# A change to a kernel

A Trainium2 kernel in Tile. Each change is traced through the code before it is run; then its result is given, and at the end why.

## The inputs

From the reference program:

~~~python
D_MODEL = 1024
BATCH = 1
SEQ = 256
DEPTH = 1
D_MIX = D_MODEL
D_MLSTM = D_MIX // 2
D_DIFF = D_MIX - D_MLSTM
ML_HEADS = 4
ML_HD = D_MLSTM // ML_HEADS
CONV_W = 4
CHUNK = 128
DA_HEADS = 4
DA_VD = D_DIFF // DA_HEADS
DA_QD = DA_VD // 2
Q_BLOCK = 128
REL_BUCKETS = 32
REL_MAX_DIST = 128
N_GROUPS = 4
EXP_PER_GROUP = 8
N_EXPERTS = N_GROUPS * EXP_PER_GROUP
TOP_K_FINE = 2
D_FF_EXP = 512
EPS = 1e-6
SUBLN_EPS = 1e-5
IN_COLS = 3 * D_MLSTM + 3 * D_DIFF
DEPTH_2 = 2
PLE_DIM = 256
D_FF = 2816
ROPE_THETA = 10000.0
RET_THETA = 10000.0
N_NORMS = 7
A_HEADS = 4
A_DK = 128
A_DV = 128
A_CHUNK = 64
B_Q_HEADS = 8
B_KV_HEADS = 2
B_HEAD_DIM = 64
B_WINDOW = 128
B_BLOCK = 128
C_HEADS = 4
C_DK = 256
C_DV = 512
C_CHUNK = 128
N_EVEN = (DEPTH_2 + 1) // 2
N_ODD = DEPTH_2 // 2
A_KW = A_HEADS * A_DK
A_VW = A_HEADS * A_DV
B_QW = B_Q_HEADS * B_HEAD_DIM
B_KW = B_KV_HEADS * B_HEAD_DIM
EVEN_IN = 2 * A_KW + 2 * A_VW + B_QW + 2 * B_KW
EVEN_OUT = A_VW + B_QW
C_KW = C_HEADS * C_DK
def setup_inputs(seed=0):
    out = dict(first_inputs(seed))
    for name, value in second_inputs(seed + 1).items():
        if name != "x":
            out[name + "_2"] = value
    return out
def setup_inputs(seed=0):
    import zlib
    import numpy as np
    out = dict(_drawn_inputs(seed))
    spreads = {}
    factors = {'b_rg': 3.401,
     'b_re': 3.521,
     'hgrn_lb_2': 6.872,
     'conv_b': 5.058,
     'm_norm_g': 3.312,
     'm_skip': 12.664,
     'da_norm_g': 2.976,
     'norm2_g': 2.815}
    for name, (base, spread) in spreads.items():
        noise = np.random.default_rng([zlib.crc32(name.encode()), seed]).standard_normal(out[name].shape)
        drawn = base * np.exp(spread * noise) if base else spread * noise
        out[name] = __import__('jax').numpy.asarray(drawn.astype(out[name].dtype))
    for name, factor in factors.items():
        out[name] = (out[name] * factor).astype(out[name].dtype)
    return out
~~~

## The kernel

This version passes the check below. Parts that the changes do not touch are left out, as marked.

~~~python
import math
from contextlib import ExitStack, contextmanager
import numpy as np
import concourse.bass as bass
import concourse.tile as tile
from concourse import mybir
F32 = mybir.dt.float32
F32R = mybir.dt.float32r
I32 = mybir.dt.int32
U32 = mybir.dt.uint32
AF = mybir.ActivationFunctionType
OP = mybir.AluOpType
AX = mybir.AxisListType.X
PSUM = bass.MemoryType.PSUM
S, D = 256, 1024
NE, EPG, NG, SLOT = 32, 8, 4, 64
# ... lines 17 to 19 left out
RP = 2
# ... lines 21 to 24 left out
P_C0 = P_A + P_E * NE
def _const_tables():
# ... lines 27 to 41 left out
    put("iota64", np.tile(1 + np.arange(SLOT), (128, 1)))
    put("pmod", (1 + p % SLOT)[:, None])
# ... lines 44 to 89 left out
_ROW = [("bmg", 8), ("lqk", 256), ("br", 36), ("onorm", 128), ("sinks", 8), ("ronorm", 512), ("post", D)]
# ... lines 91 to 99 left out
def _layout(i):
# ... lines 101 to 117 left out
    gu = np.stack([eg.reshape(NE, 8, 128, 2, 256), eu.reshape(NE, 8, 128, 2, 256)], axis=4)
    ex = cat([gu.reshape(NE, 8, 128, PW), ed.reshape(NE, 4, 128, PW)], axis=1)
# ... lines 120 to 130 left out
    qb = qb.reshape(D, 8, 64)[:, perm].reshape(D, 512)
    kv = cat([kb, vb], axis=1)
    ob = weo[512:].reshape(8, 64, D)[perm].reshape(512, D)
# ... lines 134 to 150 left out
    W = c(W.reshape(n // RP, RP, 128, PW).transpose(0, 2, 1, 3).reshape(n // RP, 128, RP * PW))
    def col(v):
        return v.reshape(-1, 128).T
    prm = {
# ... lines 155 to 159 left out
        "wr": cat([i["w_re"][0].reshape(D, 32), i["w_rg"][0]], axis=1).reshape(8, 128, 36)
# ... lines 161 to 174 left out
    return {
        "w": W,
        "xt": c(i["x"][0].T.reshape(8, 128, S).transpose(1, 0, 2)),
        "prm": c(cat([prm[k] for k, _ in _PRM], axis=1)),
        "prm2": c(cat([prm2[k] for k, _ in _PRM2], axis=1)),
        "row": c(cat([row[k].reshape(-1) for k, _ in _ROW])[None]),
# ... lines 181 to 190 left out
class Turn:
    def __init__(self, K, gain, nxt, half=False, gate=None):
        self.K, self.g, self.nxt, self.f, self.gate = K, gain, nxt, 4.0 if half else 1.0, gate
        self.z = K.tw.tile([128, 8, S], F32, name="z")
        self.wait, self.adds = [], []
        self.acc = None
    def bank(self, c, y):
        K, nc = self.K, self.K.nc
        n = y.shape[1]
        cs = slice(c, c + n)
        z = self.z[:, cs, :]
        if self.gate is not None:
            nc.scalar.activation(z, y, AF.Sigmoid)
            nc.vector.tensor_tensor(z, z, self.gate[:, cs, :], op=OP.mult)
            self.later(lambda: self.squares(c, z), c + n == 8)
            if c + n == 8:
                for f in self.adds:
                    f()
        else:
            self.squares(c, y)
            self.later(lambda: [nc.scalar.activation(z[:, i, :], y[:, i, :], AF.Copy, scale=self.g[:, c + i:c + i + 1])
                                for i in range(n)], c + n == 8)
# ... lines 213 to 216 left out
    def squares(self, c, y):
        K, nc = self.K, self.K.nc
        n = y.shape[1]
        sq = K.tw.tile([128, S], F32, name="sq7")[:, None, :] if c == 7 else K.tw.tile([128, 2, S], F32, name="sq", bufs=2)[:, :n, :]
        nc.scalar.activation(sq, y, AF.Square)
        if c == 0:
            self.acc = K.tw.tile([128, S], F32, name="zacc")
            (nc.vector if self.gate is None else nc.gpsimd).tensor_tensor(self.acc, sq[:, 0, :], sq[:, 1, :], op=OP.add)
        elif c < 7:
            def add(eng):
                for i in range(n):
                    eng.tensor_tensor(self.acc, self.acc, sq[:, i, :], op=OP.add)
            if self.gate is None:
# ... lines 230 to 234 left out
        else:
            self.last = sq[:, 0, :]
    def finish(self):
        K, nc = self.K, self.K.nc
        K.warm(3 if self.gate is None else 12)
        r = K.cols([self.acc, self.last], self.f)
        if self.gate is not None:
# ... lines 242 to 248 left out
        R = K.spread(r)
        if self.gate is not None:
            K.ahead(4)
        K.warm(3)
        def step(c):
            z = self.z[:, c, :]
            nc.vector.tensor_tensor(z, z, R, op=OP.mult)
            if self.gate is None:
# ... lines 257 to 269 left out
class Kern:
# ... lines 271 to 273 left out
    CAP = SLOT
    def __init__(self, ctx, tc, A):
# ... lines 276 to 283 left out
        self.gp = ctx.enter_context(tc.tile_pool(name="glob", bufs=1))
        ctx.enter_context(tc.manual_schedule())
        self.X = Halves(self.gp)
        self.acc = self.gp.tile([128, S], F32, name="acc")
# ... lines 288 to 322 left out
    def slot(self, r):
        return r[0].tile([128, RP * PW], F32, name=r[2])
    def load(self, eng=None):
# ... lines 326 to 328 left out
        for q in range(len(self.rings) - 1 if i < P_C0 // RP else 0, -1, -1):
# ... lines 330 to 348 left out
    def raw(self):
        if not self.pieces:
            t, self.cur = self.ring.pop(0)
            self.pieces = [t[:, i * PW:(i + 1) * PW] for i in range(RP)]
# ... lines 353 to 387 left out
    def nap(n):
        for _ in range(n):
            yield
    def pump(self, n=None):
        for _ in range(min(n or self.PUMP, len(self.side))):
# ... lines 393 to 430 left out
    def run(self, gen):
        for _ in gen:
# ... lines 433 to 449 left out
    def xT_tiles(self):
        if self.xw is None:
            return [self.slot(self.rings[2]).rearrange("p (c s) -> p c s", c=8).bitcast(F32R) for _ in range(2)]
        return (self.xw.tile([128, 8, S], F32R, name="xh"), self.xw.tile([128, 8, S], F32R, name="xl"))
    def cols(self, accs, f=1.0, eps=1e-6, vr=None):
        nc = self.nc
        p = self.bank()
        for t in range(2):
            for i, a in enumerate(accs):
                self.mm(p[:, t:t + 1], a[:, t * 128:(t + 1) * 128], self.k["ones"][:, 0:1],
                        start=i == 0, stop=i == len(accs) - 1)
        v, r = vr or [self.tw.tile([128, 2], F32, name=n, bufs=2) for n in ("cv", "cr")]
        nc.vector.tensor_scalar(v, p[:, :2], f / D, f * eps, op0=OP.mult, op1=OP.add)
        nc.gpsimd.tensor_tensor(r, v, self.k["mhalf"][:, :2], op=OP.pow)
        return r
# ... lines 465 to 471 left out
    def prepare(self, gain, norm=True, step=None, more={}):
        nc, X = self.nc, self.X
        hi, lo = self.xT = self.xT_tiles()
        def low(c):
            if gain is None:
                nc.vector.tensor_tensor(lo[:, c, :], X[:, c, :], hi[:, c, :].bitcast(F32), op=OP.subtract)
            else:
                nc.vector.scalar_tensor_tensor(lo[:, c, :], X[:, c, :], gain[:, c:c + 1], hi[:, c, :].bitcast(F32),
                                               op0=OP.mult, op1=OP.subtract)
        def squares(c):
            if c == 0:
                nc.scalar.activation(self.acc, X[:, c, :], AF.Square)
# ... lines 484 to 486 left out
            nc.gpsimd.tensor_tensor(self.acc, self.acc, q, op=OP.add)
        for c in range(8):
# ... lines 489 to 493 left out
            if c:
                low(c - 1)
            if c in more and self.left:
                self.split(more[c])
        low(7)
        if 8 in more and self.left:
            self.split()
    def warm(self, n):
        p = self.bank()
        for _ in range(n):
            self.mm(p, self.zero[:, :128], self.zero, start=True, stop=True)
    def begin(self, side=4):
        b = [self.bank() for _ in range(2)]
        w = [self.take() for _ in range(4)]
# ... lines 508 to 511 left out
        for i0 in range(0, 4, side):
# ... lines 513 to 515 left out
            for c in range(8):
                if c == 7 and i0 + side == 4 and not self.norm:
                    self.r = self.cols([self.acc])
# ... lines 519 to 536 left out
    def reach(self):
        R = self.tw.tile([128, S], F32, name="R")
# ... lines 539 to 545 left out
    def out(self, n):
        b = [self.bank() for _ in range(n)]
# ... lines 548 to 568 left out
    def bank(self):
        return self.ps.tile([128, 512], F32, name="pb")
    def block1(self):
        nc, tc, A = self.nc, self.tc, self.A
        with ExitStack() as cx:
            self.xw = None
            self.tw = cx.enter_context(tc.tile_pool(name="twA", bufs=1))
# ... lines 576 to 578 left out
            dp = cx.enter_context(tc.tile_pool(name="dramA", bufs=1, space=bass.MemoryType.DRAM))
# ... lines 580 to 598 left out
            mqk = t4([128, D], "a")
# ... lines 600 to 627 left out
            bd = dp.tile([4, 128 * 384], F32, name="bd")
# ... lines 629 to 632 left out
            wk = cw.enter_context(tc.tile_pool(name="wkA", bufs=2, side="right"))
# ... lines 634 to 637 left out
            def conv(h, pc):
                acc = cact[:, h, :]
                w = pr["convw"][:, 4 * h:4 * h + 4]
                nc.vector.tensor_scalar(acc, pc[:, :S], w[:, 3:4], pr["convb"][:, h:h + 1], op0=OP.mult, op1=OP.add)
                for j in (2, 1, 0):
                    o = 3 - j
                    nc.vector.scalar_tensor_tensor(acc[:, o:], pc[:, :S - o], w[:, j:j + 1], acc[:, o:],
                                                   op0=OP.mult, op1=OP.add)
                return acc
# ... lines 647 to 727 left out
            def mheads(hs, v, mT, hn, mv):
                for h in hs:
# ... lines 730 to 741 left out
                    wt = wk.tile([128, 384], F32, name="wt")
                    yield
                    nc.vector.scalar_tensor_tensor(wt, p[:, :384], 128.0 ** -0.5, e, op0=OP.mult, op1=OP.mult)
                    yield
                    p = bank()
                    self.mm(p[:, 0:129], wt[:, :128], vtok[:, 0, h, :], start=True, stop=True)
                    self.mm(p[:, 256:385], wt[:, 128:256], vtok[:, 0, h, :], start=True, stop=False)
                    self.mm(p[:, 256:385], wt[:, 256:384], vtok[:, 1, h, :], start=False, stop=True)
# ... lines 750 to 862 left out
            pvm = [bank() for _ in range(2)]
# ... lines 864 to 876 left out
            zs = self.sq
# ... lines 878 to 901 left out
                ready.add(h)
                if h == 0:
                    self.side.append(heads((0, 2)))
                if h == 1:
                    self.side.append(heads((1, 3)))
            pvd = [bank() for _ in range(2)]
            self.run(self.tok(pvd, xT, 512))
            for t in range(2):
                nc.vector.tensor_scalar(vd[:, t, :], pvd[t], rc[:, t:t + 1], None, op0=OP.mult)
            ready.add("v")
            pz = []
            for hh in (0, 2):
                p = bank()
                for h in (hh, hh + 1):
                    self.feat(p[:, (h - hh) * S:(h - hh + 1) * S], xT)
                    self.pump()
                pz.append(p)
            self.rings[2][1] = 2
            self.fill()
            for i, p in enumerate(pz):
                o = zs[:, 2 * i:2 * i + 2, :]
                self.scaled(o, two(p), R)
                nc.scalar.activation(o, o, AF.Sigmoid)
            ready.add("z")
            po = self.out(4)
            self.X = Halves(self.gp)
            xr = []
            def reload(tag):
                t = t4([128, 4, S], tag)
                c = 4 * len(xr)
                nc.scalar.dma_start(t, A["xt"][:, c:c + 4, :])
                xr.append(t)
            def close(c, y):
                b = c // 2
                o = self.X[:, 2 * b:2 * b + 2, :]
                nc.vector.tensor_tensor(o, xr[b // 2][:, 2 * (b % 2):2 * (b % 2) + 2, :], y, op=OP.add)
                sq = self.sq[:, 2 * (b % 2):2 * (b % 2) + 2, :]
                nc.scalar.activation(sq, o, AF.Square)
                if b == 0:
                    nc.gpsimd.tensor_tensor(self.acc, sq[:, 0, :], sq[:, 1, :], op=OP.add)
                elif b < 3:
                    for i in range(2):
                        nc.gpsimd.tensor_tensor(self.acc, self.acc, sq[:, i, :], op=OP.add)
                else:
                    nc.vector.tensor_tensor(sq[:, 0, :], sq[:, 0, :], sq[:, 1, :], op=OP.add)
            for c in (4, 5, 6, 7, 0, 1):
                while c not in done:
                    self.pump()
                self.down(po, ym[c] if c < 4 else yd[c - 4], self.piece())
                self.pump()
                if c == 7:
                    reload("a")
            self.drain()
            cw.close()
            self.add_ring(self.cx, 3, "right")
            for _ in range(3):
                self.load(nc.gpsimd)
            reload("c")
            self.ahead(2)
            self.tail(po, [(ym[c], self.take()) for c in (2, 3)], close)
    def ahead_of_experts(self, cx):
        self.cx = cx
        ep = cx.enter_context(self.tc.tile_pool(name="early", bufs=1))
        self.x = ep.tile([128, 2, D], F32, name="x")
        self.sq = ep.tile([128, 4, S], F32, name="sq")
        self.lg = ep.tile([128, 2, 40], F32, name="lg")
        self.vr = [ep.tile([128, 2], F32, name=n) for n in ("rsv", "rs")]
        self.wr, self.br, self.n2 = (ep.tile([128, n], F32, name=f"early{i}") for i, n in enumerate((288, 36, 8)))
    def early_loads(self, pr):
        nc, r = self.nc, self.A["row"]
        a, n = _RA["br"]
        nc.scalar.dma_start(self.br, bass.AP(tensor=r.tensor, offset=r.offset + a, ap=[[0, 128], [1, n]]))
        nc.vector.tensor_copy(self.n2, pr["norm2"])
        nc.gpsimd.memset(self.lg[:, :, 36:], -3e38)
        nc.vector.tensor_tensor(self.wr.rearrange("p (c e) -> p c e", c=8), pr["wr"].rearrange("p (c e) -> p c e", c=8),
                                pr["norm2"][:, :, None].to_broadcast([128, 8, 36]), op=OP.mult)
    def moe(self):
        nc, tc, A, k = self.nc, self.tc, self.A, self.k
        with ExitStack() as cx:
            one = cx.enter_context(tc.tile_pool(name="oneB", bufs=1))
# ... lines 982 to 996 stand in the diff
                sel = sels[g] = wk.tile([128, 2, 4, SLOT], F32R, name="sel")
                xgs[g] = self.x.rearrange("p t (a s) -> p (t a) s", s=S) if g % 2 else xg
                for t in range(2):
                    nc.vector.tensor_tensor(sel[:, t], rk[:, t, 4 * g:4 * g + 4, None].to_broadcast([128, 4, SLOT]),
                                            k["iota64"][:, None, :].to_broadcast([128, 4, SLOT]), op=OP.is_equal)
            with ExitStack() as cr:
                rp = cr.enter_context(tc.tile_pool(name="rt", bufs=1))
                bank = self.bank
                lg, rs = self.lg, self.vr[1]
                pl, tok = [bank() for _ in range(2)], []
                def logits(cs):
                    for c in cs:
                        for t in range(2):
                            self.mm(pl[t][:, :36], self.X[:, c, t * 128:(t + 1) * 128], self.wr[:, 36 * c:36 * c + 36],
                                    start=c == 0, stop=c == 7)
                def rows(c0):
                    for t in range(2):
                        q, cs = bank(), slice(c0 * 128, c0 * 128 + 512)
                        for c in range(4):
                            self.mm(q[:, c * 128:(c + 1) * 128], self.X[:, c0 + c, t * 128:(t + 1) * 128], k["ident"],
                                    start=True, stop=True)
                        nc.scalar.activation(h2[0][:, t, cs], q, AF.Copy)
                        tok.append((t, cs, q))
# ... lines 1020 to 1032 stand in the diff
                ex = rp.tile([128, 2, 2 + NG], F32, name="ex")
                nc.scalar.activation(ex[:, 0, 0:1], self.zero[:, :1].bitcast(F32), AF.Exp)
                nc.gpsimd.tensor_copy(gate[:, :, 32], rs)
                mg = rp.tile([128, 2, 8], F32, name="mg")
                ig = rp.tile([128, 2, 8], U32, name="ig")
                fg = rp.tile([128, 2], F32, name="fg")
                oh = rp.tile([128, 2, NG], F32, name="oh")
                i8 = k["iota8"]
                for t in range(2):
                    nc.vector.max(mg[:, t, :], lg[:, t, 32:])
                for t in range(2):
                    nc.vector.max_index(ig[:, t, :], mg[:, t, :], lg[:, t, 32:])
                nc.vector.tensor_copy(fg, ig[:, :, 0])
                nc.vector.tensor_tensor(oh, i8[:, None, :NG].to_broadcast([128, 2, NG]),
                                        fg[:, :, None].to_broadcast([128, 2, NG]), op=OP.is_equal)
                pd = rp.tile([128, 2, NG, EPG], F32, name="pd")
                le = rp.tile([128, 2, EPG], F32, name="le")
                nc.vector.tensor_tensor(pd, lg[:, :, :32].rearrange("p t (g e) -> p t g e", g=NG),
                                        oh[:, :, :, None].to_broadcast([128, 2, NG, EPG]), op=OP.mult)
                nc.vector.tensor_reduce(le, pd.rearrange("p t g e -> p t e g"), axis=AX, op=OP.add)
                me = rp.tile([128, 2, 8], F32, name="me")
                ie = rp.tile([128, 2, 8], U32, name="ie")
                fe = rp.tile([128, 2, 2], F32, name="fe")
                for t in range(2):
                    nc.vector.max(me[:, t, :], le[:, t, :])
                for t in range(2):
                    nc.vector.max_index(ie[:, t, :], me[:, t, :], le[:, t, :])
                nc.vector.tensor_copy(fe, ie[:, :, :2])
                o1 = rp.tile([128, 2, 2, EPG], F32, name="o1")
                nc.vector.tensor_tensor(o1, i8[:, None, None, :].to_broadcast([128, 2, 2, EPG]),
                                        fe[:, :, :, None].to_broadcast([128, 2, 2, EPG]), op=OP.is_equal)
                a8 = rp.tile([128, 2, EPG], F32, name="a8")
                nc.vector.tensor_tensor(a8, o1[:, :, 0, :], o1[:, :, 1, :], op=OP.add)
                as_ = rp.tile([128, 2, 32], F32, name="as")
                def spot(dst, src):
                    nc.vector.tensor_tensor(dst.rearrange("p t (g e) -> p t g e", g=NG),
                                            src[:, :, None, :].to_broadcast([128, 2, NG, EPG]),
                                            oh[:, :, :, None].to_broadcast([128, 2, NG, EPG]), op=OP.mult)
                spot(as_, a8)
                p = bank()
                self.mm(p[:, 0:32], k["stri"], as_[:, 0, :], start=True, stop=True)
                self.mm(p[:, 32:64], k["ones"], as_[:, 0, :], start=True, stop=False)
                self.mm(p[:, 32:64], k["stri"], as_[:, 1, :], start=False, stop=True)
                pm = bank()
                for t in range(2):
                    self.mm(pm[:1, :32], k["ones"][:, 0:1], as_[:, t, :], start=t == 0, stop=t == 1)
                low(2)
                nc.vector.scalar_tensor_tensor(rk, p[:, :64].rearrange("p (t e) -> p t e", t=2), 1.0, as_,
                                               op0=OP.add, op1=OP.mult)
                m1 = rp.tile([1, 1], F32, name="m1")
# ... lines 1083 to 1088 stand in the diff
                self.warm(6)
                select(0)
                sg = rp.tile([128, 2], F32, name="sg")
                w12 = rp.tile([128, 2, 2], F32, name="w12")
                g8 = rp.tile([128, 2, EPG], F32, name="g8")
                nc.vector.tensor_tensor(ex[:, :, 2:], lg[:, :, 32:36], mg[:, :, 0:1].to_broadcast([128, 2, NG]), op=OP.subtract)
                nc.vector.tensor_tensor(ex[:, :, 0:1], me[:, :, 1:2], me[:, :, 0:1], op=OP.subtract)
                nc.gpsimd.memset(ex[:, :, 1:2], 0.0)
                nc.scalar.activation(ex, ex, AF.Exp)
                low(3)
                nc.vector.tensor_reduce(sg, ex[:, :, 2:], axis=AX, op=OP.add)
                nc.vector.scalar_tensor_tensor(sg, ex[:, :, 0], 1.0, sg, op0=OP.add, op1=OP.mult)
                nc.vector.reciprocal(sg, sg)
                nc.vector.tensor_copy(w12[:, :, 0], sg)
                nc.vector.tensor_tensor(w12[:, :, 1], ex[:, :, 0], sg, op=OP.mult)
                nc.vector.tensor_tensor(o1, o1, w12[:, :, :, None].to_broadcast([128, 2, 2, EPG]), op=OP.mult)
                nc.vector.tensor_tensor(g8, o1[:, :, 0, :], o1[:, :, 1, :], op=OP.add)
# ... lines 1106 to 1113 stand in the diff
                for cc in (c, c + 1):
                    for t in range(2):
                        for q in range(2):
                            self.mm(p[:, (cc - c) * S:(cc - c + 1) * S], h2[q][:, t, cc * 128:(cc + 1) * 128],
                                    sels[g][:, t].rearrange("p a b -> p (a b)"),
                                    start=t == 0 and q == 0, stop=t == 1 and q == 1)
                for cc in (c, c + 1):
                    nc.scalar.activation(xgs[g][:, cc, :], p[:, (cc - c) * S:(cc - c + 1) * S], AF.Copy,
                                         scale=self.n2[:, cc:cc + 1])
            def prep(e):
                g, j = divmod(e, 4)
                p = self.bank()
                self.mm(p[:, :S], k["ident"][:32, e:e + 1].to_broadcast([32, 128]), rkT, start=True, stop=True)
                for t in range(2):
                    for q in range(2):
                        self.mm(p[64 * q:64 * q + 64, S:S + 2], sels[g][:, t, j].bitcast(F32), gate[:, t, e::32 - e],
                                start=t == 0, stop=t == 1)
                slt = wk.tile([128, S], F32R, name="slt")
                gs = wk.tile([128, 2], F32, name="gs")
                nc.vector.tensor_scalar(slt, p[:, :S], k["pmod"], None, op0=OP.is_equal)
                nc.vector.tensor_copy(gs, p[:, S:S + 2])
                slot[e] = slt, gs
            def combine(e, slt, b):
                for c in (2 * b, 2 * b + 1):
                    for q in range(2):
# ... lines 1139 to 1147 stand in the diff
                if j == 0 and e + 4 < NE:
# ... lines 1149 to 1154 stand in the diff
                                r[:, q * 512:(q + 1) * 512], start=c == 0, stop=c == 7)
                    self.raw_done()
                slt, gs = slot.pop(e)
                nc.scalar.activation(hid, gu[:, :256], AF.Silu, scale=gs[:, 1:2])
                nc.vector.scalar_tensor_tensor(hid, gu[:, 256:], gs[:, 1:2], hid, op0=OP.mult, op1=OP.mult)
                if g + 1 in sels:
                    gather(g + 1, 2 * j)
                if last:
                    combine(*last, 0)
                    combine(*last, 1)
                p = self.bank()
                for b in range(2):
                    self.mm(p[:, b * 128:(b + 1) * 128], hid[:, b * 128:(b + 1) * 128], k["ident"], start=True, stop=True)
                nc.vector.tensor_copy(hT, p[:, :S].rearrange("p (a b) -> p a b", a=2))
                if e + 1 < NE:
                    prep(e + 1)
                if last:
                    combine(*last, 2)
                    combine(*last, 3)
                y = [self.bank() for _ in range(2)]
                for q in range(2):
                    for b in range(2):
                        r = self.raw()
                        for n in range(2):
                            self.mm(y[n][64 * q:64 * q + 64], hT[:, b, 64 * q:64 * q + 64], r[:, n * 512:(n + 1) * 512],
                                    start=b == 0, stop=b == 1)
                        self.raw_done()
# ... lines 1182 to 1187 stand in the diff
                    xs = [one.tile([128, 8, S], F32R, name="xs" + q, tag="h2" + q) for q in "hl"]
                    for c in range(0, 8, 2):
                        self.hilo(*[t[:, c:c + 2, :] for t in xs], self.X[:, c:c + 2, :])
                if e == NE - 3:
                    for c in range(8):
                        for t in xs:
# ... lines 1194 to 1200 stand in the diff
            d, res, gc, u = (self.sq[:, i, :] for i in range(4))
            res = res[:, :64].rearrange("p (t e) -> p t e", t=2)
            nc.vector.scalar_tensor_tensor(res, rk, float(self.CAP), gate[:, :, :32], op0=OP.is_gt, op1=OP.mult)
# ... lines 1204 to 1217 stand in the diff
                nc.gpsimd.dma_start(gc, gd[bass.ds(e, 1)].rearrange("o t p -> o (t p)").to_broadcast([128, S]))
                def weights(i):
                    nc.gpsimd.dma_start(wt, A["w"][bass.ds(e * (P_E // RP) + (P_EXP0 // RP + i), 1)]
                                        .rearrange("o p (r c) -> (o p) r c", r=RP))
                for i in range(4):
                    weights(i)
                    for r in range(RP):
                        c = i * RP + r
                        for t in range(2):
                            for q in range(2):
                                self.mm(banks[2 * t + q], h2T[:, c, t * 128:(t + 1) * 128], wt[:, r, q * 512:(q + 1) * 512],
                                        start=c == 0, stop=c == 7)
                for t in range(2):
                    for q in range(2):
                        p = banks[2 * t + q]
                        nc.scalar.activation(hid[:, t, q, :], p[:, :256], AF.Silu)
                        nc.vector.tensor_tensor(hid[:, t, q, :], hid[:, t, q, :], p[:, 256:], op=OP.mult)
                for f in range(4):
                    for t in range(2):
                        self.mm(spare[:, t * 128:(t + 1) * 128], hid[:, t, f // 2, (f % 2) * 128:(f % 2) * 128 + 128],
                                k["ident"], start=True, stop=True)
                    nc.vector.tensor_copy(hT[:, f, :], spare[:, :S])
                for i in range(2):
                    weights(4 + i)
                    for r in range(RP):
                        f = i * RP + r
                        for c in range(8):
                            self.mm(banks[c // 2][:, (c % 2) * S:(c % 2 + 1) * S], wt[:, r, c * 128:(c + 1) * 128],
                                    hT[:, f, :], start=f == 0 and c % 2 == 0, stop=f == 3 and c % 2 == 1)
                for c in range(8):
                    nc.vector.tensor_tensor(u, banks[c // 2][:, (c % 2) * S:(c % 2 + 1) * S], gc, op=OP.mult)
                    nc.vector.tensor_tensor(self.X[:, c, :], self.X[:, c, :], u, op=OP.add)
    def block2(self, parts=None, first=True):
        tc = self.tc
        with ExitStack() as cx:
            self.LA = self.LC
            self.sp, self.old, self.rings = None, self.rings[1:3], self.rings[:1]
            self.xw = cx.enter_context(tc.tile_pool(name="xwC", bufs=1))
            self.tw = cx.enter_context(tc.tile_pool(name="twC", bufs=1))
            self.left, self.pend = RP * self.ntiles - max(P_C0, RP * self.first_tile), []
            todo = parts or [s for l in range(2) for s in
                             (("ffn", l, 0), ("even",) if l == 0 else ("odd",), ("ffn", l, 2), ("ple", l))]
            if first:
                self.first(todo[0])
            else:
                self.enter(todo[0])
            for s, n in zip(todo, todo[1:] + [None]):
                getattr(self, s[0])(*s[1:], n)
    def pre_of(self, s):
        return {"ffn": lambda: self.pre[s[1], s[2]], "even": lambda: self.pre[0, 1], "odd": lambda: self.pre[1, 1],
                "ple": lambda: None}[s[0]]()
    def enter(self, nxt, step=None):
        self.ahead()
        self.prepare(self.pre_of(nxt), nxt[0] != "ple", step)
    def first(self, nxt):
        nc, X, tw = self.nc, self.X, self.tw
        hi, lo = self.xT = self.xT_tiles()
        g = tw.tile([128, 8], F32, name="fg")
        nc.gpsimd.tensor_tensor(g, self.pre_of(nxt), self.normf, op=OP.mult)
        n2 = tw.tile([128, 8], F32, name="fn2")
        nc.gpsimd.tensor_tensor(n2, self.normf, self.normf, op=OP.mult)
        ps = [p.rearrange("p (c s) -> p c s", c=2) for p in self.sums]
        self.split(nc.gpsimd)
        self.split(nc.gpsimd)
        for b in range(5):
            for c in range(2 * b, 2 * b + 2):
                if b < 4:
                    nc.scalar.activation(hi[:, c, :], ps[b][:, c % 2, :], AF.Copy, scale=g[:, c:c + 1])
            for c in range(2 * b - 2, 2 * b):
                if b:
                    nc.vector.scalar_tensor_tensor(lo[:, c, :], ps[b - 1][:, c % 2, :], g[:, c:c + 1],
                                                   hi[:, c, :].bitcast(F32), op0=OP.mult, op1=OP.subtract)
        for _ in range(2):
            self.split()
        q = []
        pq = tw.tile([128, 3, S], F32, name="fpq")
        def squares(b):
            cs = slice(2 * b, 2 * b + 2)
            nc.scalar.activation(X[:, cs, :], ps[b], AF.Copy)
            q.append(tw.tile([128, 2, S], F32, name="sq", bufs=2))
# ... lines 1298 to 1307 left out
        def norm():
# ... lines 1309 to 1316 left out
            nc.vector.tensor_scalar(m, p[:, :4], 1.0 / D, None, op0=OP.mult)
# ... lines 1318 to 1325 left out
            R = tw.tile([128, S], F32, name="R1")
# ... lines 1327 to 1338 left out
    def ffn(self, l, j, nxt):
        nc, tc = self.nc, self.tc
        with ExitStack() as cx:
# ... lines 1342 to 1345 left out
            wk = cx.enter_context(tc.tile_pool(name="wffn", bufs=2))
            b = self.begin(2 if self.norm else 4)
            pre, held = [], []
            if self.norm:
                self.LA = 2
                pre = [self.bank() for _ in range(2)]
# ... lines 1352 to 1357 left out
            _, R = self.reach()
# ... lines 1359 to 1405 left out
    def project(self, l):
        nc = self.nc
        self.pp = self.pw.tile([128, 8, S], F32, name="pp")
        w = [self.take() for _ in range(2)]
# ... lines 1410 to 1426 left out
    def last(self, l):
# ... lines 1428 to 1430 left out
        for _ in self.proj:
            pass
        y = [self.bank() for _ in range(4)]
# ... lines 1434 to 1449 left out
        w = [self.take() for _ in range(2)]
# ... lines 1451 to 1483 left out
    def ple(self, l, nxt):
# ... lines 1485 to 1487 left out
        for _ in self.proj:
# ... lines 1489 to 1498 left out
        turn = self.turn(self.gain[l, 3], nxt, gate=self.pp)
# ... lines 1500 to 1523 left out
    def early_even(self):
        nc, A, one = self.nc, self.A, self.pw
# ... lines 1526 to 1536 left out
        def ang(a, _):
# ... lines 1538 to 1552 left out
    def even(self, nxt):
        nc, tc, A, k = self.nc, self.tc, self.A, self.k
        with ExitStack() as cx:
            one = cx.enter_context(tc.tile_pool(name="oneE", bufs=1))
            wk = cx.enter_context(tc.tile_pool(name="wkE", bufs=2))
# ... lines 1558 to 1581 left out
            def hgrn(h):
# ... lines 1583 to 1623 left out
                ub = [self.bank() for _ in range(2)]
# ... lines 1625 to 1682 left out
            def qtrans():
# ... lines 1684 to 1694 left out
                for _ in range(3):
# ... lines 1696 to 1758 left out
            def pair(width=512):
                b = [self.bank() for _ in range(2)]
# ... lines 1761 to 1776 left out
            for _ in range(2):
# ... lines 1778 to 1797 left out
            yy = [[yT[j][:, c, :] for j in range(2)] for c in range(8)]
            for c in range(6):
                while c not in ready:
                    self.pump()
                self.down(y, yy[c], self.piece())
# ... lines 1803 to 1807 left out
            self.tail(y, [(yy[c], self.take()) for c in (6, 7)], turn.bank)
# ... lines 1809 to 1811 left out
        nc, A, one = self.nc, self.A, self.pw
# ... lines 1813 to 1825 left out
    def odd(self, nxt):
        nc, tc, A, k = self.nc, self.tc, self.A, self.k
        with ExitStack() as cx:
            one = cx.enter_context(tc.tile_pool(name="oneO", bufs=1))
            wk = cx.enter_context(tc.tile_pool(name="wkO", bufs=2))
# ... lines 1831 to 1838 left out
            yy, done = {}, set()
# ... lines 1840 to 1845 left out
            def retain(h, q, kk, v, g):
# ... lines 1847 to 1855 left out
                o = [self.bank() for _ in range(2)]
# ... lines 1857 to 1878 left out
                yy[h] = [[yT[j][:, c, :] for j in range(2)] for c in range(4)]
                done.add(h)
                yield
            def out(h, n=4):
                while h not in done:
                    self.pump()
                for c in range(n):
                    self.down(y, yy[h][c], self.piece())
            for h in range(4):
# ... lines 1888 to 1901 left out
                b = [self.bank() for _ in range(2)]
# ... lines 1903 to 1906 left out
                b = [self.bank() for _ in range(2)]
# ... lines 1908 to 1918 left out
            self.tail(y, [(yy[3][c], self.take()) for c in (2, 3)], turn.bank)
            turn.finish()
        self.px.close()
def build(ctx, tc, A):
    K = Kern(ctx, tc, A)
# ... lines 1924 to 1928 left out
def kernel(**inputs):
# ... lines 1930 to 1936 left out
    A["out"] = nc.dram_tensor("out_0_dram", (S, D), F32, kind="ExternalOutput").ap()
# ... lines 1938 to 1940 left out
    return np.ascontiguousarray(r.results[0]["out_0_dram"].reshape(1, S, D))
~~~

## The check

Each version is built for the chip and then run in the instruction-level simulator with its race detector on. The run must end, and the outputs must be finite and agree with the reference within bounds. A version can fail by a data race, a semaphore race, a deadlock, NaN or inf, wrong values, a read of memory that it has not written, or a refusal by the build. The simulator fills memory that was never written with NaN and refuses most reads of bytes that still belong to an earlier tile. Tile gives a tile its slot at its first write; tiles of one tag take their slots in the order in which the code first writes them, while other ready work may be reordered; a deadlock over slots is found when the kernel is built. The race detector takes semaphore waits and drains, with what follows from them, as order. Queue order serves between TensorE's matmuls and transposes, except in the row-tile case below; on another engine it does not order a compute instruction's write after an earlier compute instruction's read, whatever the distance. It also counts as data races, when nothing orders them, two engines on one PSUM bank and 32-partition quadrant, reads included; two matmuls from different row tiles of one tiling mode into one bank and quadrant; and two Pool instructions in which different Q7 cores both read or both write the same 16 partitions, the cores being counted from each operand's start partition. A wait on an engine's compute instruction covers its earlier compute instructions. Most reads of SBUF or PSUM bytes last written under another tensor's name are refused, padding included.

## Change 1, to the kernel above

~~~diff
--- before.py
+++ after.py
@@ -982,15 +982,15 @@
             dp = cx.enter_context(tc.tile_pool(name="dramB", bufs=1, space=bass.MemoryType.DRAM))
             self.add_ring(cx, self.EXTRA_B)
             self.fill()
-            h2 = (one.tile([128, 2, D], F32R, name="h2h"), one.tile([128, 2, D], F32R, name="h2l"))
+            h2 = (one.tile([128, 2, D], F32R, name="h2h", tag="h2h"), one.tile([128, 2, D], F32R, name="h2l", tag="h2l"))
             rkT = one.tile([32, S], F32, name="rkT")
             rk = one.tile([128, 2, 32], F32, name="rk")
             gate = one.tile([128, 2, 33], F32, name="gate")
             mi = one.tile([1, 1], I32, name="mi")
             mf = one.tile([1, 1], F32, name="mf")
             wk = cx.enter_context(tc.tile_pool(name="wkB", bufs=2))
-            xg = wk.tile([128, 8, 4 * SLOT], F32, name="xg", bufs=1)
-            over = wk.tile([128, 2 * D], F32, name="over", tag="yy", bufs=1)
+            xg = wk.tile([128, 8, 4 * SLOT], F32, name="xg", tag="xg", bufs=1)
+            yy = wk.tile([128, 2, 2, 512], F32R, name="yy", bufs=1)
             hid, hT = self.sq[:, 0, :], self.sq[:, 1, :].rearrange("p (a b) -> p a b", a=2)
             sels, xgs, slot = {}, {}, {}
             def select(g):
@@ -1020,13 +1020,11 @@
                 def low(n):
                     t, cs, q = tok[n]
                     nc.vector.tensor_tensor(h2[1][:, t, cs], q, h2[0][:, t, cs].bitcast(F32), op=OP.subtract)
-                logits(range(6))
+                logits(range(8))
+                self.cols([self.acc, self.sq[:, 2, :]], vr=self.vr)
                 rows(0)
-                logits((6, 7))
                 low(0)
-                self.cols([self.acc, self.sq[:, 2, :]], vr=self.vr)
                 rows(4)
-                low(1)
                 for t in range(2):
                     nc.vector.scalar_tensor_tensor(lg[:, t, :36], pl[t][:, :36], rs[:, t:t + 1], self.br,
                                                    op0=OP.mult, op1=OP.add)
@@ -1083,6 +1081,7 @@
                 nc.vector.tensor_reduce(m1, pm[:1, :32], axis=AX, op=OP.max)
                 nc.vector.tensor_copy(mi, m1)
                 nc.vector.memset(mf, 0.0)
+                low(1)
                 p = bank()
                 for t in range(2):
                     self.mm(p[:32, t * 128:(t + 1) * 128], rk[:, t, :], k["ident"], start=True, stop=True)
@@ -1106,8 +1105,6 @@
                 spot(gate[:, :, :32], g8)
                 nc.vector.tensor_copy(rkT, p[:32, :S])
             acc = self.sums = [self.bank() for _ in range(4)]
-            self.overflow(dp, rk, gate, mi, acc, self.bank(), xg, over)
-            yy = wk.tile([128, 2, 2, 512], F32R, name="yy", tag="yy", bufs=1)
             nc.scalar.activation(mf, mf, AF.Silu)
             def gather(g, c):
                 p = self.bank()
@@ -1139,9 +1136,8 @@
                         self.mm(acc[b][:, (c % 2) * S:(c % 2 + 1) * S],
                                 yy[:, q, c // 4, (c % 4) * 128:(c % 4) * 128 + 128], slt,
                                 start=e == 0 and q == 0 and c % 2 == 0, stop=e == NE - 1 and c % 2 == 1 and q == 1)
-            for c in range(0, 8, 2):
-                gather(0, c)
-            prep(0)
+            gather(0, 0)
+            gather(0, 2)
             last = None
             for e in range(NE):
                 g, j = divmod(e, 4)
@@ -1149,6 +1145,10 @@
                     select(g + 1)
                 gu = self.bank()
                 for c in range(8):
+                    if e == 0 and c in (2, 4):
+                        gather(0, c + 2)
+                    if e == 0 and c == 6:
+                        prep(0)
                     r = self.raw()
                     for q in range(2):
                         self.mm(gu[64 * q:64 * q + 64], xgs[g][:, c, j * SLOT:(j + 1) * SLOT],
@@ -1182,6 +1182,10 @@
                 for n in range(2):
                     self.hilo(yy[:, 0, n, :], yy[:, 1, n, :], y[n], gs[:, 0:1])
                 last = e, slt
+                if e == NE - 5:
+                    room = [wk.tile([128, 2 * D], F32, name="wto", tag="xg", bufs=1)]
+                    room += [one.tile([128, 2 * D], F32, name="over" + q, tag="h2" + q) for q in "hl"]
+                    self.overflow(dp, rk, gate, mi, [self.bank() for _ in range(4)], *room)
                 if e == NE - 4:
                     eye = wk.tile([128, 128], F32R, name="eye", tag="xg", bufs=1)
                     nc.vector.tensor_copy(eye, k["ident"])
@@ -1194,7 +1198,7 @@
                             self.mm(acc[c // 2][:, (c % 2) * S:(c % 2 + 1) * S], eye, t[:, c, :], start=False, stop=False)
             for b in range(4):
                 combine(*last, b)
-    def overflow(self, dp, rk, gate, mi, banks, spare, wt, hT):
+    def overflow(self, dp, rk, gate, mi, banks, wt, hT, h2T):
         nc, tc, A, k = self.nc, self.tc, self.A, self.k
         over = nc.values_load(mi[0:1, 0:1], min_val=0, max_val=S)
         with tc.If(over > self.CAP):
@@ -1204,14 +1208,15 @@
             gd = dp.tile([32, 2, 128], F32, name="gd")
             for t in range(2):
                 nc.gpsimd.dma_start(gd[:, t, :].rearrange("e p -> p e"), res[:, t, :], allow_slow_non_contiguous=True)
-            h2T = self.x.rearrange("p t (a s) -> p (t a) s", s=S)
+            h2T = h2T.rearrange("p (a s) -> p a s", s=S)
+            spare = banks[0]
             for t in range(2):
                 nc.vector.tensor_scalar(d[:, t * 128:(t + 1) * 128], k["ident"], self.vr[1][:, t:t + 1], None, op0=OP.mult)
             self.mm(spare[:, :S], k["ones"], d, start=True, stop=True)
             for c in range(8):
                 nc.vector.scalar_tensor_tensor(h2T[:, c, :], self.X[:, c, :], self.n2[:, c:c + 1], spare[:, :S],
                                                op0=OP.mult, op1=OP.mult)
-            wt = wt.rearrange("p a s -> p (a s)").rearrange("p (r c) -> p r c", r=RP)
+            wt = wt.rearrange("p (r c) -> p r c", r=RP)
             hid = hT[:, :D].rearrange("p (t q f) -> p t q f", t=2, q=2)
             hT = hT[:, D:].rearrange("p (f s) -> p f s", f=4)
             with tc.For_i(0, NE, 1) as e:
~~~

### Trace

1. The diff, hunk by hunk.
 - Allocations: `h2` gets explicit tags "h2h" and "h2l", `xg` gets tag "xg". `over` (tag "yy") goes, and `yy` is created up front.
 - Routing: `logits(range(8))` in one go, `cols` moved before `rows(0)`, `low(1)` removed from after `rows(4)`.
 - `low(1)` re-inserted after the `mf` memset.
 - The early `overflow` call and the late `yy` allocation are removed.
 - `gather(0, c)` is cut to c = 0 and 2 before the loop. The other two and `prep(0)` go inside expert 0's K loop.
 - At e == NE-5 = 27: tiles `wto` (tag "xg"), `overh`, `overl` (tags "h2h", "h2l"), four new banks, and the call to `overflow`.
 - `overflow`: `h2T` becomes a parameter, `spare = banks[0]`, and `wt` is rearranged from a 2-D tile.

2. Sizes. `h2` is 2·1024·4 = 8192 bytes per partition. `over*` is 2048·4 = 8192, and `xs` is 8·256·4 = 8192. `xg` is 8·256·4 = 8192, `wto` 8192, `eye` 512. `yy` is 2·2·512·4 = 8192, equal to the old `over`. No tag grows, so the space question ends there.

3. Routing order. Does `cols` read finished data? It reads `self.acc` and `self.sq[:, 2, :]`. The latter is written in `close` for b == 3, where the slice starts at 2·(3%2) = 2, by `tensor_tensor(sq[:, 0, :], ...)`. That code runs in block1's `tail`, before this. `rs` is still written before `lg` is formed from it. `logits` starts each `pl[t]` at c == 0 and stops at c == 7 in its own bank.

4. PSUM banks in routing. `tok[n]` holds its bank until `low(n)`. First writes run pl0, pl1, cols, q0, q1, q2, q3, p, pm. Before pm, `low(0)` frees q0, the `v` read frees cols, and the `lg` instructions free both pl banks. With q1 now kept longer, q1, q2, q3, p and pm are live: five. `low(2)` then frees q2, `rk` frees p, `m1` frees pm, and `low(1)` frees q1 before the next `p = bank()`. Each release is an instruction standing earlier in the code than the write needing it, so no cycle over slots arises.

5. Is `h2[1]` complete before the first gather? The calls are `low(0)`, `low(2)`, `low(1)`, `low(3)`, and `tok` has four entries: (t=0, 0:512), (t=1, 0:512), (t=0, 512:1024), (t=1, 512:1024). All four blocks are written before `gather(0, 0)` is issued. `low(1)` writes different columns or tokens from the others, so its lateness alters no value.

6. Expert 0, by hand. c = 0,1 read `xgs[0][:, 0:2]`, from `gather(0, 0)`. At c = 2 `gather(0, 4)` is issued, and c = 2,3 read what `gather(0, 2)` wrote. At c = 4 `gather(0, 6)` is issued and columns 4,5 exist. At c = 6 `prep(0)` runs and columns 6,7 exist. Every column is written before its read.

7. Do those matmuls disturb the open `gu` group? A `first_mm` clears bits only in the bank it writes, as the Trainium skill's PSUM page states. `gather` and `prep` each take their own `self.bank()`, and `gu` is a different live tile, thus another bank. `slot.pop(0)` comes after the c loop, after `prep(0)` filled `slot[0]`; `rkT` is copied before the loop. `select(1)` now precedes the last gathers of group 0, and `sel` has two buffers from `wkB`, so `sels[0]` stays.

8. The `acc` banks used to be first written inside `overflow`. Now their first write is `combine` at e = 1 with last e = 0. It passes `start=e == 0 and q == 0 and c % 2 == 0`: the even c clears the bank's bits and overwrites, and the odd c finds clear bits and overwrites. No initial write is lost.

9. At the end of e = 27, are the reused slots dead?
 - `xg`: g = 27//4 = 6 is even, so expert 27's `gu` matmuls are its last readers. Group 7 lives in `self.x`. `wto` follows them.
 - `h2`: its last reader is `gather(7, 6)`, at j = 3 of e = 27, before the call. At e = 28 the test `e + 4 < NE` is 32 < 32, false, so no group 8 exists.
 - `self.x` now holds group 7, live through e = 31. The removed line `h2T = self.x.rearrange(...)` would have destroyed it; the new `h2T` is `overl`. The only alias is gone.

10. `self.sq` is a second alias: `d` is row 0 (`hid`) and `res` is row 1 (`hT`). Expert 27's `hT` was last read by its `y` matmuls, before the call, and expert 28 writes `hid` later. Tile orders both by access history. Expert 27's `slt`, `slot[28]` and `yy` lie in other tiles, so pending `combine(27)` data survive.

11. Banks in `overflow`. `acc` holds four. Those of `gu`, `gather`, the transpose, `prep(28)` and both `y` have all had their reads issued (`hilo` covers `y`). Four new banks plus four make eight, the chip's count. The pool's size is in left-out lines; the peak is exactly eight, and block2's `self.sums` beside other banks is consistent with that. First writes go banks[0] (spare), then 1, 2, 3, matching t, q order.

12. Does `spare = banks[0]` clobber a sum? The broadcast result is read by all eight `h2T` instructions before the loop's first matmul. In the loop, `hid` reads all four banks, banks[0] included, in the t,q loop before the f loop writes `spare`. Each f copies `spare[:, :S]` to `hT` before the next f. The down products then restart each bank at f == 0, c even. Nothing live is overwritten.

13. Are the tiles written before read under their own names? `overl` gets all of c 0..7; `overh`'s first half gets `hid`, its second half all four f of `hT`; `wto` is filled by `weights(i)` before each use. If the branch is skipped, none is read. Afterwards `eye` and `xs` take the slots at e = 28 and are written whole. Dtypes stay F32 as `self.x`, `xg` and `over` were, so the matmul operands keep their kind.

14. Result order. `overflow` adds into `self.X` at 27, and `hilo` of `self.X` into `xs` is at 28, after it. The corrections therefore reach `acc` at e = 29. `mi`, `rk`, `gate`, `n2` and `vr` are not written between routing and the call. The weight DMA slots in flight across the branch rest on left-out `load` lines; PE reads freeing them precede the branch in code.

15. No fault was found. The riskiest new access is the conditional use of the "h2l" and "xg" slots in mid-loop, closed by `if j == 0 and e + 4 < NE` and the even group 6. Next is the exact fit of eight banks, closed by `hilo` reading both `y` banks before the call. The forecast is a pass.

Verdict before the run: it passes the check (chance of passing: 77 in 100).

### Result

The version passed the check.

## Why change 1 passed

A near version read memory that it had not written, or went out of bounds:

~~~text
RuntimeError: Attempt to read data for sbuf tensor h2l_1633 (id: 209) accessed memory that's potentially conflicting with
  - w2_1353 (line 361, 
~~~

From that version to this one:

~~~diff
--- before.py
+++ after.py
@@ -1082,4 +1082,5 @@
                 nc.vector.tensor_copy(mi, m1)
                 nc.vector.memset(mf, 0.0)
+                low(1)
                 p = bank()
                 for t in range(2):
~~~

The most fragile edit moves `low(1)`: it is removed after `rows(4)` and re-inserted after `nc.vector.memset(mf, 0.0)`. `rows(0)` appends `tok` entries for t=0 and t=1 over columns 0:512, and `rows(4)` the same for 512:1024. So `tok[1]` is t=1, columns 0:512, and only `low(1)` writes that quarter of `h2[1]`.

`gather(0, 0)` and `gather(0, 2)` cover cc = 0 to 3 and use `h2[q][:, t, cc * 128:(cc + 1) * 128]` for both t and both q. With t=1, q=1 they read exactly that quarter. In this version all four `low` calls stand before the first gather, so the tile is full.

The near version differs only by lacking that line. Its run stopped on a read of `h2l_1633`, whose bytes conflicted with `w2_1353`: an earlier tile's data sat where the low part was never stored. The message as printed does not name the reading instruction; likely it is the matmul of `gather(0, 0)`. The deciding rule comes from the check: most reads of bytes last written under another tensor's name are refused.

The mid-loop `overflow` is also kept safe. At e = 27 `gather(7, 6)` is the last reader of `h2`, expert 27's `gu` matmuls are the last readers of `xg`, and `h2T` no longer aliases `self.x`, which holds group 7.

On a chip. No chip run of this version is shown, and a pass in the simulator leaves that open.

The trace in hindsight. The forecast was right. Step 5 decided it: it listed the four `tok` blocks and found all four `low` calls ahead of `gather(0, 0)`, the very point on which the near version fails. Step 9 is false in "The only alias is gone": `d, res, gc, u` are still rows of `self.sq`, and rows 0 and 1 are also `hid` and `hT`; step 10 gives the true position. Step 11 left the size of the PSUM pool to unseen lines and step 14 left the weight slots to the unseen `load`. The pass settles both for the simulator, but does not show whether the `tc.If` branch was taken, so the bank use inside `overflow` is not shown to have run.

To carry over. When a call that fills one part of a tile is moved, list which part each call writes and confirm that every part is written, under that tile's name, before the first reader of the whole.
